# A change to a kernel

A Trainium2 kernel in raw Bass. Each change is traced through the code before it is run; then its result is given, and at the end why.

## The inputs

From the reference program:

~~~python
D_MODEL = 1024
BATCH = 1
SEQ = 1024
DEPTH = 1
DEC_BATCH = 8
DEC_SEQ = 4
PAST_LEN = 8192
PAGE_SIZE = 128
POOL_WIDTH = D_MODEL // 2
POOL_WINDOWS = (2, 4, 8, 16)
N_POOL_GROUPS = len(POOL_WINDOWS)
POOL_GROUP = POOL_WIDTH // N_POOL_GROUPS
POOL_PAD = max(POOL_WINDOWS) - 1
N_HEADS = 8
N_KV_HEADS = 2
HEAD_DIM = 64
GQA_GROUP = N_HEADS // N_KV_HEADS
ATTN_WIDTH = N_HEADS * HEAD_DIM
WINDOW = 128
ATTN_BLOCK = 128
D_FF = 4 * D_MODEL
RMS_EPS = 1e-6
NEG_INF = -1e30
IN_SIZES = (POOL_WIDTH, ATTN_WIDTH, N_KV_HEADS * HEAD_DIM, N_KV_HEADS * HEAD_DIM, D_MODEL, D_MODEL)
IN_SPLITS = tuple(int(s) for s in np.cumsum(IN_SIZES)[:-1])
IN_WIDTH = int(sum(IN_SIZES))
kernel_name = "hybrid_pool_swa_gated_decoder_step"
_drawn_inputs = setup_inputs
def setup_inputs(seed: int = 0) -> dict:
    key = jax.random.key(seed)
    ks = jax.random.split(key, 24)
    f32 = jnp.float32
    nrm = lambda k, shape, s: jax.random.normal(k, shape, f32) * s
    return {
        "x_prompt": nrm(ks[0], (BATCH, SEQ, D_MODEL), 1.0),
        "x_sample": nrm(ks[1], (DEC_BATCH, DEC_SEQ, D_MODEL), 1.0),
        "cache_k": nrm(ks[2], (DEPTH, DEC_BATCH, WINDOW, N_KV_HEADS, HEAD_DIM), 1.0),
        "cache_v": nrm(ks[3], (DEPTH, DEC_BATCH, WINDOW, N_KV_HEADS, HEAD_DIM), 1.0),
        "state_pool": nrm(ks[4], (DEPTH, DEC_BATCH, POOL_PAD, POOL_WIDTH), 1.0),
        "c_prompt": nrm(ks[5], (BATCH, D_MODEL), 1.0),
        "c_sample": nrm(ks[6], (DEC_BATCH, D_MODEL), 1.0),
        "w_ada": nrm(ks[7], (DEPTH, D_MODEL, 6 * D_MODEL), 0.5 * D_MODEL ** -0.5),
        "b_ada": nrm(ks[8], (DEPTH, 6 * D_MODEL), 0.01),
        "norm1_g": 1.0 + nrm(ks[9], (DEPTH, D_MODEL), 0.05),
        "w_in": nrm(ks[10], (DEPTH, D_MODEL, IN_WIDTH), D_MODEL ** -0.5),
        "w_pool": nrm(ks[11], (DEPTH, N_POOL_GROUPS, POOL_GROUP, POOL_GROUP), POOL_GROUP ** -0.5),
        "pool_scale": 1.0 + nrm(ks[12], (DEPTH, POOL_WIDTH), 0.1),
        "attn_sinks": nrm(ks[13], (DEPTH, N_HEADS), 1.0),
        "w_a": nrm(ks[14], (DEPTH, POOL_WIDTH, D_MODEL), POOL_WIDTH ** -0.5),
        "w_b": nrm(ks[15], (DEPTH, ATTN_WIDTH, D_MODEL), ATTN_WIDTH ** -0.5),
        "w_out": nrm(ks[16], (DEPTH, D_MODEL, D_MODEL), D_MODEL ** -0.5),
        "norm2_g": 1.0 + nrm(ks[17], (DEPTH, D_MODEL), 0.05),
        "w_up": nrm(ks[18], (DEPTH, D_MODEL, D_FF), D_MODEL ** -0.5),
        "w_down": nrm(ks[19], (DEPTH, D_FF, D_MODEL), D_FF ** -0.5),
        "final_g": 1.0 + nrm(ks[20], (D_MODEL,), 0.05),
    }
def setup_inputs(seed=0):
    import zlib
    import numpy as np
    out = dict(_drawn_inputs(seed))
    spreads = {}
    factors = {'b_ada': 3.522, 'pool_scale': 3.581, 'attn_sinks': 8.0, 'norm2_g': 2.732}
    for name, (base, spread) in spreads.items():
        noise = np.random.default_rng([zlib.crc32(name.encode()), seed]).standard_normal(out[name].shape)
        drawn = base * np.exp(spread * noise) if base else spread * noise
        out[name] = __import__('jax').numpy.asarray(drawn.astype(out[name].dtype))
    for name, factor in factors.items():
        out[name] = (out[name] * factor).astype(out[name].dtype)
    return out
~~~

## The kernel

This version passes the check below. Parts that the changes do not touch are left out, as marked.

~~~python
import concourse.bass as bass
from concourse import mybir
from contextlib import ExitStack
F32 = mybir.dt.float32
F32R = mybir.dt.float32r
ALU = mybir.AluOpType
ACT = mybir.ActivationFunctionType
AX = mybir.AxisListType
P = 128
D = 1024
DK = D // P
TP = 1024
NB, NT = 8, 4
TS = NB * NT
T = TP + TS
# ... lines 16 to 30 left out
EPS = 1e-6
# ... lines 32 to 41 left out
HB = T // 4
SB = 88
# ... lines 44 to 50 left out
STEPS = [(u[0], s, i) for s, u in enumerate(UNITS) for i in range(4 if u[0] == "plain" else 7)]
N_UP = len(STEPS)
STEPS += [("down", g, i, q) for g in range(2) for i in range(7) for q in range(4)]
N_STEPS = len(STEPS)
FIRST = [STEPS.index((u[0], s, 0)) for s, u in enumerate(UNITS)]
DOWN = {st[1:]: n for n, st in enumerate(STEPS) if st[0] == "down"}
# ... lines 57 to 59 left out
TURNS = [(n, toks(n)) for n in range(N_STEPS - 4)] + [(n, (tok,)) for tok in range(2) for n in range(N_STEPS - 4, N_STEPS)]
# ... lines 61 to 63 left out
DOWN_RAW = [(n, w) for n in range(N_UP, N_STEPS) for w in (("11",), ("21", "22"), ("11",), ("12",), ("11", "21"), ("12",), ("22",))[STEPS[n][2]]]
# ... lines 65 to 71 left out
SPLIT = {m: [n for n in range(3, N_STEPS) if split_at(n) == m] for m in range(N_STEPS)}
SUMMED = {m: [n for n in SUM_NO if summed_at(n) == m] for m in range(N_STEPS)}
def released(r, down):
# ... lines 75 to 81 left out
    if kind == "plain":
        n += ("11", "12", "21", "22").index(w)
# ... lines 84 to 87 left out
    return "lo", n, n - 3
D_AT_STEP = {N_UP - 3: ((0, 0), (0, 1)), N_UP - 2: ((0, 2), (0, 3))}
for kk in range(1, 14):
    D_AT_STEP[N_UP + 4 * (kk - 1) + 1] = ((kk, 0), (kk, 1))
    D_AT_STEP[N_UP + 4 * (kk - 1) + 2] = ((kk, 2), (kk, 3))
# ... lines 93 to 99 stand in the diff
    return 3 if W_AB <= u < W_O else 1
REST_SLOT = (0, 1, 0, 1, 0, 1, 1, 1)
REST_AT = {2: 0, 4: 1, 6: 2, 8: 3, 10: 4, 12: 5, 15: 6, 18: 7}
def rest_landed(n):
    return 16 * REST_SLOT[:n + 1].count(REST_SLOT[n])
# ... lines 105 to 119 left out
def wait(eng, sem, value):
    if value > 0:
        eng.wait_ge(sem, value)
class Chain:
    def __init__(self, eng, sem):
        self.eng, self.sem, self.k = eng, sem, 0
    def step(self, ins):
        self.k += 1
        ins.then_inc(self.sem, 1)
        self.eng.wait_ge(self.sem, self.k)
class Banks:
    def __init__(self):
        self.n, self.of = [0] * 8, {}
    def take(self, bank, name):
        n = self.n[bank]
        self.n[bank] += 1
        self.of[name] = (bank, n)
        return n
def hybrid_decoder_step(nc, a, outs):
    y_p, y_s, nk_p, nv_p, npool_p, nk_s, nv_s, npool_s = outs
    ctx = ExitStack()
    with ctx:
        def sem(name):
            return ctx.enter_context(nc.semaphore(name))
# ... lines 144 to 146 left out
        def at(name, offset, shape, dt=F32):
            size = 4
            for s in shape[1:]:
                size *= s
            assert offset % 32 == 0 and offset + size <= arena_bytes, (name, offset, size)
            return nc.alloc_sbuf_tensor_at(name, shape, dt, offset=arena_at + offset)
        ROW = 4 * T
        RA, RB, RC, RD = 0, 8 * ROW, 16 * ROW, 32 * ROW
# ... lines 155 to 170 left out
        ident = small("ident", [P, P])
        ones = small("ones", [P, P])
# ... lines 173 to 175 left out
        half = small("half", [P, 9])
# ... lines 177 to 179 left out
        m_ffn = m
# ... lines 181 to 198 left out
        sq_x = at("sq_x", m_pool + ROW, [P, D])
# ... lines 200 to 206 left out
        HB4 = 4 * HB
        RF = RD + 4 * ROW + 16384
        st = at("st", m_ffn, [P, 7, 2, HB])
        acc2 = at("acc2", m_ffn + 2 * HB4, [P, 2 * HB])
        x_res = at("x_res", m_ffn + 4 * HB4, [P, 4, HB])
        sq_t = at("sq_t", m_ffn + 10 * HB4, [P, 2, HB])
# ... lines 213 to 218 stand in the diff
        RR = RF + 4096 + 4 * HB4
        up_raw = [at(f"up_raw{k}", RR + 2048 * k, [P, 4, P]) for k in range(6)]
        m1_t = at("m1_t", RR + 12288, [P, 2, HB])
        m5_t = at("m5_t", RR + 12288 + 2 * HB4, [P, 2, HB])
        R2 = [at(f"R2{k}", RR + 12288 + 2 * HB4 * k, [P, 2 * HB]) for k in range(2)]
# ... lines 224 to 230 left out
        x1 = at("x1", RA, [P, DK, T])
        X_AT = [[RB + 14 * ROW * tok + 2 * ROW * ((x + tok) % 7) for x in range(7)] for tok in range(2)]
# ... lines 233 to 244 left out
        y_out = [at(f"y_out{q}", X_AT[q // 2][T3] + 4096 * (q % 2), [P, D]) for q in range(4)]
# ... lines 246 to 298 left out
        psum = ctx.enter_context(nc.psum_tensor("psum", [P, 8, 512], F32))
# ... lines 300 to 303 left out
        free = [sem(f"free{b}") for b in range(8)]
# ... lines 305 to 331 left out
        s_done, b_hi_done, b_lo_done, half_done = sem("s_done"), sem("b_hi_done"), sem("b_lo_done"), sem("half_done")
        c_done, x_done, t_done = sem("c_done"), sem("x_done"), sem("t_done")
        st_sent = [sem(f"st_sent{k}") for k in range(3)]
        d_in, dh_done, dl_done = [[sem(f"d_in{k}_{tok}") for tok in range(2)] for k in range(2)], sem("dh_done"), sem("dl_done")
        x2_done = sem("x2_done")
# ... lines 337 to 342 stand in the diff
        last_of = {}
        def cols(t):
            return slice(TC[t], TC[t] + TW[t])
        def weights(u):
            if u == 0:
# ... lines 348 to 382 left out
        def y_landed(y):
            return 16 * sum(1 + (Y[m] == (1, 1, 2)) for m in range(y % 4, y + 1, 4))
# ... lines 385 to 396 left out
        def _(pe):
            mm = nc.tensor.matmul
# ... lines 399 to 402 left out
            def tile(name, bank, t, u, xhi, xlo, ks=range(DK)):
                whi, wlo = weights(u)
                wait(pe, free[bank], take(bank, name))
# ... lines 406 to 409 left out
            def turn_vectors():
# ... lines 411 to 415 left out
                nc.tensor.transpose(psum[:, 3, P:P + 68], v_row[0:68, :], ident[0:68, 0:68]).then_inc(ready[3], 1)
# ... lines 417 to 422 left out
            def spread(g):
                wait(pe, free[g], take(g, ("R", g)))
# ... lines 425 to 430 left out
            for b in range(BLK + 1):
                rows = P if b < BLK else TS
                pe.wait_ge(x_land[b], 16)
                for hf in range(2):
                    bank = 4 + 2 * (b % 2) + hf
                    wait(pe, free[bank], take(bank, ("x", b, hf)))
# ... lines 437 to 444 left out
            def ada_rows(name, slot):
                wait(pe, free[6], take(6, name))
# ... lines 447 to 450 left out
            def copied(name):
                b, n = turn[name]
                pe.wait_ge(free[b], n + 1)
            def ada_turn(name, s, rows):
                copied(rows)
                wait(pe, free[7], take(7, name))
                nc.tensor.transpose(psum[:, 7, 0:P], ada_row[:, s, :], ident[:, :]).then_inc(ready[7], 1)
# ... lines 458 to 466 left out
            for k in range(DK):
                if k in (1, 2, 4):
                    pair_rows(k // 2 + 1)
                for s in range(2):
# ... lines 471 to 475 left out
                    for t in range(3):
                        if k == 0:
                            wait(pe, free[3 * s + t], take(3 * s + t, ("z", s, t)))
# ... lines 479 to 484 left out
            def sample_turns():
                for hf in range(2):
                    wait(pe, free[3 + hf], take(3 + hf, ("kc", hf)))
# ... lines 488 to 545 left out
            def turn_values(i):
                wait(pe, free[7], take(7, ("v", i)))
                nc.tensor.transpose(psum[:, 7, 0:P], z[:, VZ, i * P:(i + 1) * P], ident[:, :]).then_inc(ready[7], 1)
            def scores(i):
                k0 = P if i == 0 else 0
                pe.wait_ge(qk_lo_done, i + 1)
                for c in range(G):
                    for step in range(3):
                        for kv in range(NKV):
                            bank = 3 + 2 * kv + c // 2
                            if c % 2 == 0 and step == 0:
                                wait(pe, free[bank], take(bank, ("s", i, kv, c // 2)))
# ... lines 558 to 563 left out
            def turn_probs(i, kv):
                pe.wait_ge(p_done, 2 * i + kv + 1)
                for kk in ([1] if i == 0 else [0, 1]):
                    bank = 3 + 2 * kv + kk
                    wait(pe, free[bank], take(bank, ("pt", i, kv, kk)))
# ... lines 569 to 571 left out
            def weigh(i):
# ... lines 573 to 576 left out
                wait(pe, free[7], take(7, ("o", i)))
# ... lines 578 to 582 left out
            def pool_map(g):
                pe.wait_ge(w_lo_done, W_P + 1)
                pe.wait_ge(d_lo_done, g + 1)
                for t in range(3):
                    wait(pe, free[t], take(t, ("pool", g, t)))
                    mm3(psum[:, t, 0:TW[t]], wp_hi[:, g, :], wp_lo[:, g, :], d_hi[:, cols(t)], d_lo[:, cols(t)], True, True).then_inc(ready[t], 1)
            for i in range(BLK):
# ... lines 590 to 605 left out
                if i == 5:
                    pe.wait_ge(tail_done, 1)
                    wait(pe, free[3], take(3, "pool_last"))
# ... lines 609 to 611 left out
                    wait(pe, free[4], take(4, "pool_tail"))
# ... lines 613 to 615 left out
            for j in range(N_AB):
# ... lines 617 to 619 left out
                if j == 0:
                    for b0, xhi, xlo, c0 in ((0, a_hi, a_lo, 0), (3, o_hi, o_lo, 4)):
                        for k in range(4):
                            pe.wait_ge(s_lo_done, c0 + k + 1)
                            for t in range(3):
                                if k == 0:
                                    wait(pe, free[b0 + t], take(b0 + t, ("ab", j, b0 // 3, t)))
# ... lines 627 to 634 left out
            def token_sums(tok):
                pe.wait_ge(acc_done, 16 * tok + 16)
                wait(pe, free[6], take(6, ("ss2", tok)))
# ... lines 638 to 640 left out
            def spread2(tok):
                pe.wait_ge(diag2_done, tok + 1)
                for n in range(2):
                    wait(pe, free[7 - n], take(7 - n, ("R2", tok, n)))
                    mm(psum[:, 7 - n, 0:HB], ones[0:SB, :], diag2[0:SB, 3 * n:3 * n + 3, :], start=True, stop=True).then_inc(ready[7 - n], 1)
            for tok in range(2):
                for j in range(DK):
# ... lines 648 to 654 left out
                    for n in range(2):
# ... lines 656 to 658 left out
                        wait(pe, free[bank], take(bank, ("o", tok, j, n)))
# ... lines 660 to 665 left out
            def pair(b, name):
                wait(pe, free[b], take(b, name))
                if b not in used_pairs:
                    used_pairs.add(b)
                    wait(pe, free[b + 1], banks.n[b + 1])
            def turn_back(y, b):
                tok, n, r = Y[y]
                c0 = 2 * HB * tok + HB * n + SB * r
                pair(b, ("y", y))
# ... lines 675 to 680 stand in the diff
                kind, i = STEPS[n][0], STEPS[n][2]
                hi, lo = operand(n)
                pe.wait_ge(b_lo_done, n + 1)
                if kind == "plain":
                    if i % 2 == 0:
                        bank = (bank + 2) % 6
                        pair(bank, ("f", n + 1, 0))
                    for m, x in enumerate(((X11, X12), (X21, X22))[i % 2]):
                        if x not in at_hand:
                            at_hand.add(x)
                            pe.wait_ge(h2_done, H2_H.index((0, x)) + 1)
# ... lines 692 to 694 left out
                else:
                    late = kind == "down" and STEPS[n][1] == 1 and i >= 5
                    bank = (bank + 2) % (4 if late else 8)
                    pair(bank, ("f", n, ts[0]))
                    for m, tok in enumerate(ts):
                        if kind == "up":
                            if (tok, i) not in at_hand:
                                at_hand.add((tok, i))
                                pe.wait_ge(h2_done, H2_H.index((tok, i)) + 1)
# ... lines 704 to 716 left out
                if e in Y_AT:
                    y = Y_AT.index(e)
                    if y == 0:
                        pe.wait_ge(x2_done, 1)
# ... lines 721 to 729 stand in the diff
            def there(name):
                bank, n = turn[name]
                act.wait_ge(ready[bank], n + 1)
                return free[bank]
            def freed(name):
                bank, n = turn[name]
                act.wait_ge(free[bank], n + 1)
            def f(t):
                return t.bitcast(F32)
            def y_square(y):
                there(("y", y))
                wait(act, yss_done, y)
# ... lines 742 to 747 stand in the diff
                    there(last_of[held_before(u)])
                fn(weights(u)[0][:, 0:(NG if u == W_P else DK), :], w_raw[u % 2][:, 0:(NG if u == W_P else DK), :], ACT.Copy).then_inc(w_hi_done, 1)
            act.dma_start(c_row[0:1, :], a["c_prompt"]).then_inc(c_in, 16)
            act.dma_start(c_row[1:NC, :], a["c_sample"]).then_inc(c_in, 16)
# ... lines 752 to 755 left out
            for g in range(G):
                act.dma_start(sink_s[g * TS:(g + 1) * TS, :], a["attn_sinks"][0].rearrange("(v g) -> g v", g=G)[g].partition_broadcast(TS), allow_slow_non_contiguous=True).then_inc(tab_in, 16)
# ... lines 758 to 760 left out
            def vector_copies():
                act.wait_ge(const_done, 4)
                cv_free = there("cv")
                fn(c_pad[:, :, 0:NC], psum[:, 3, 0:P].rearrange("p (j c) -> p j c", c=16)[:, :, 0:NC], ACT.Copy).then_inc(pad_done, 1)
                fn(vec[:, :], psum[:, 3, P:P + 68], ACT.Copy).then_inc(cv_free, 1)
                state_free = there("state")
                fn(pool_s[:, :, :, 0:PAD], psum[:, 2, 0:480].rearrange("p (g b r) -> p g b r", g=NG, b=NB), ACT.Copy).then_inc(state_free, 1)
            def x_copy(b):
                n = P if b < BLK else TS
                for hf in range(2):
                    done = there(("x", b, hf))
                    fn(xT[:, 4 * hf:4 * hf + 4, b * P:b * P + n], psum[:, 4 + 2 * (b % 2) + hf, :].rearrange("p (j c) -> p j c", c=P)[:, :, 0:n], ACT.Copy).then_inc(done, 1)
            def r_copy(g):
                done = there(("R", g))
                fn(R[:, cols(g)], psum[:, g, 0:TW[g]], ACT.Copy).then_inc(done, 1)
            def row_copy(name, s, before):
# ... lines 777 to 779 left out
                fn(ada_row[:, s, :], psum[:, 6, 0:P], ACT.Copy).then_inc(done, 1)
# ... lines 781 to 800 left out
            def z_copy(u, t):
                done = there(("z", u, t))
                fn(z[:, Z_ROW[u], cols(t)], psum[:, turn["z", u, t][0], 0:TW[t]], ACT.Copy).then_inc(done, 1)
# ... lines 804 to 813 left out
            for u in range(2, N_Z):
# ... lines 815 to 819 left out
                for t in range(3):
# ... lines 821 to 824 left out
                    if i == 12:
                        there(("kc", 0))
                        there(("kc", 1))
                        fn(ks_hi[:, 0:NB * WIN].rearrange("p (b k) -> p b k", b=2), psum[:, 3:5, :], ACT.Copy).then_inc(ks_hi_done, 1)
                        fn(ks_hi[:, NB * WIN:SK], z[:, KZ, TP:T], ACT.Copy).then_inc(ks_hi_done, 1)
                        done = there("kv")
                        fn(kv_out[:, 0:256], psum[:, 5, 0:256], ACT.Copy).then_inc(kv_copied, 1)
                        fn(kv_out[0:TS, 256:512], psum[0:TS, 5, 256:512], ACT.Copy).then_inc(done, 1)
                    if i in (16, 18):
                        sample_exp((i - 16) // 2)
                    if i in (19, 21):
# ... lines 836 to 840 left out
                        fn(pst_hi[:, 0:NB, :].rearrange("p (b k) c -> p b (k c)", b=2), psum[:, 4:6, :], ACT.Copy).then_inc(pst_hi_done, 1)
                        there(("st", kv, 2))
                        fn(pst_hi[0:TS, NB, :], psum[0:TS, 3, 0:P], ACT.Copy).then_inc(pst_hi_done, 1)
                    if i in (20, 22):
# ... lines 845 to 847 left out
                        fn(z[h, Q0:Q0 + G, TP:T], psum[h, 6, 0:P].rearrange("p (c t) -> p c t", c=G), ACT.Copy).then_inc(done, 1)
                    z_copy(u, t)
            def gate_copy(i, which, t):
                done = there(("g", W_G + 2 * i + which, t))
                wait(act, g_saved[which], 16 * i)
                fn(g_out[:, which, cols(t)], psum[:, t, 0:TW[t]], ACT.Copy).then_inc(done, 1)
# ... lines 854 to 859 left out
            def pt_copy(i, kv):
# ... lines 861 to 863 left out
                for kk in range(kk0, 2):
                    done = there(("pt", i, kv, kk))
                    fn(pT[:, kv, kk, :], psum[:, 3 + 2 * kv + kk, :], ACT.Copy).then_inc(done, 1)
            for i in range(BLK):
# ... lines 868 to 870 left out
                fn(v_tok[:, i % 2, :], psum[:, 7, 0:P], ACT.Copy).then_inc(done, 1)
# ... lines 872 to 877 left out
                if 1 <= i < 5:
                    for t in range(3):
                        done = there(("pool", i - 1, t))
                        fn(z[:, U0 + i - 1, cols(t)], psum[:, t, 0:TW[t]], ACT.Identity, scale=vec[:, NMOD + 2 * DK + i - 1:NMOD + 2 * DK + i]).then_inc(done, 1)
                if i < 4:
                    act.wait_ge(pool_done, i + 1)
                    act.wait_ge(sent_kv, 16 * 18)
                    fn(d_hi[:, :], z[:, U0 + i, :], ACT.Copy).then_inc(d_hi_done, 1)
# ... lines 886 to 890 left out
                fn(z[:, Q0:Q0 + G, i * P:(i + 1) * P], psum[:, 7, :].rearrange("p (c t) -> p c t", c=G), ACT.Copy).then_inc(done, 1)
# ... lines 892 to 903 left out
            for k in range(4):
                fn(a_hi[:, k, :], z[:, U0 + k, :], ACT.Copy).then_inc(s_hi_done, 1)
            freed(("o", BLK - 1))
            for k in range(4):
                fn(o_hi[:, k, :], z[:, Q0 + k, :], ACT.Copy).then_inc(s_hi_done, 1)
# ... lines 909 to 921 left out
            def h2_act(what, tok, x):
# ... lines 923 to 931 left out
                else:
                    if x in (X11, X12, X21, X22):
                        act.wait_ge(n2_raw, H2_X.index((tok, x)) + 1)
                    else:
                        act.wait_ge(n2_t, H2_T.index((tok, x)) + 1)
                    if x == T3:
                        act.wait_ge(n2_t, H2_T.index((tok, T3)) + 1)
                        if tok == 0:
                            act.wait_ge(h2_done, H2_H.index((0, X12)) + 1)
                    if tok and x == X22:
                        act.wait_ge(h2s_done, 1)
                    fn(xh[tok][x][:, :, :], xr[tok][x][:, :, :], ACT.Copy).then_inc(n2_hi, 1)
            def r2_copy(tok):
                for n in range(2):
                    done = there(("R2", tok, n))
                    fn(R2[tok][:, HB * n:HB * n + HB], psum[:, 7 - n, 0:HB], ACT.Copy).then_inc(done, 1)
            def block_hi(n):
# ... lines 949 to 956 left out
                fn(operand(n)[0][:, :, :], place[:, 0:k, :], ACT.Copy, scale=-1.0 if STEPS[n][0] != "plain" and STEPS[n][2] == 6 else 1.0).then_inc(b_hi_done, 1)
            for tok in range(2):
                for j in range(DK):
                    u = W_O + DK * tok + j
                    if u + 1 == W_O + DK:
                        for b in range(6):
                            act.wait_ge(free[b], turn["ab", N_AB - 1, b // 3, b % 3][1] + 1)
# ... lines 964 to 968 left out
                    for n in range(2):
                        m = 16 * tok + 2 * j + n
                        freed(("o", tok, j, n))
                        wait(act, acc_done, m - 1)
                        fn(sq_t[:, m % 2, :], x1[:, j, blk(tok, n)], ACT.Square).then_inc(sq_done, 1)
# ... lines 974 to 979 left out
            def square_relu(x, done):
                act_chain.step(fn(x, x, ACT.Relu))
                fn(x, x, ACT.Square).then_inc(done, 1)
# ... lines 983 to 987 left out
            def d_high(kk, k):
                tok, ks = k // 2, slice(4 * (k % 2), 4 * (k % 2) + 4)
                act.wait_ge(d_in[kk % 2][tok], 16 * (kk // 2 + 1))
                fn(dh[kk % 2][tok][:, ks, :], dr[kk % 2][tok][:, ks, :], ACT.Copy).then_inc(dh_done, 1)
            for e, (n, ts) in enumerate(TURNS):
# ... lines 993 to 1007 left out
                if kind == "plain" and i % 2:
# ... lines 1009 to 1011 left out
                    for k in ((1,), (2, 0))[i // 2]:
                        wait(act, st_sent[k], stored(v))
                    if i == 1:
                        wait(act, st_sent[0], stored(v))
# ... lines 1016 to 1018 left out
                    fn(c, c, ACT.Square).then_inc(x_done, 1)
                    fn(d, d, ACT.Square).then_inc(x_done, 1)
                if kind == "up":
                    p = turn["f", n, ts[0]][0]
                    p = psum[:, p:p + len(ts), 0:HB]
                    if i < 2:
# ... lines 1025 to 1030 left out
                        fn((m1_t, m5_t)[i][:, sl, :], p, ACT.Copy).then_inc(done, 1)
# ... lines 1032 to 1035 left out
                if kind == "down" and i == 0:
                    q = STEPS[n][3]
                    done = there(("f", n, 0))
                    if v:
                        freed(("f", DOWN[0, 5, q], 0))
                    bank, _ = turn["f", n, 0]
                    fn(u_down[:, q, :, :], psum[:, bank:bank + 2, 0:HB], ACT.Copy).then_inc(done, 1)
                if n == 2:
                    r2_copy(1)
                for what in F2_ACT.get(n, ()):
                    h2_act(*what)
# ... lines 1047 to 1056 stand in the diff
            ch = Chain(dve, dve_c)
            def f(t):
                return t.bitcast(F32)
            def there(name):
                bank, n = turn[name]
                dve.wait_ge(ready[bank], n + 1)
                return free[bank]
            def freed(name):
                bank, n = turn[name]
                dve.wait_ge(free[bank], n + 1)
# ... lines 1067 to 1072 left out
            tt(c_sil[0:NC, :], c_sil[0:NC, :], c_row[0:NC, :], ALU.mult).then_inc(c_silu, 1)
            def square(b):
                n = P if b < BLK else TS
                dve.wait_ge(x_land[b], 16)
                wait(dve, x_sq, b)
                nc.vector.tensor_tensor_reduce(out=sq_x[0:n, :], in0=x_in[b][0:n, :], in1=x_in[b][0:n, :], scale=1.0, scalar=0.0,
                                               op0=ALU.mult, op1=ALU.add, accum_out=ssq[0:n, b:b + 1]).then_inc(x_sq, 1)
            def mean(g):
                n = 3 if g < 2 else 2
                dve.wait_ge(x_sq, 3 * g + 3)
                last = ts_(rms[:, 3 * g:3 * g + n], ssq[:, 3 * g:3 * g + n], 1.0 / D, EPS, ALU.mult, ALU.add)
                if g == 2:
                    last = ts_(rms[0:TS, BLK:BLK + 1], ssq[0:TS, BLK:BLK + 1], 1.0 / D, EPS, ALU.mult, ALU.add)
# ... lines 1086 to 1102 left out
            def pair_add(p):
# ... lines 1104 to 1108 left out
                dve.wait_ge(done, turn["turned", p][1] + 1)
# ... lines 1110 to 1112 left out
            def rest_add(n):
# ... lines 1114 to 1116 left out
                dve.wait_ge(done, turn["rturned", n][1] + 1)
            def norm(j):
                wait(dve, h_done, j - 1)
                stt(nrm[:, j % 2, :], xT[:, j, 0:TP], gain1[:, j, 0:1], R[:, 0:TP], ALU.mult, ALU.mult).then_inc(n_tmp, 1)
            def norm_lo(j):
                dve.wait_ge(n_hi, j + 1)
                stt(h_lo[:, j, 0:TP], nrm[:, j % 2, :], mod[:, j, 0:1], f(h_hi[:, j, 0:TP]), ALU.add, ALU.subtract).then_inc(h_done, 1)
# ... lines 1124 to 1142 left out
            def pool_group(g):
# ... lines 1144 to 1163 left out
                stt(us, cur_s[:, :, PAD:PAD + NT], 1.0 / w, us, ALU.mult, ALU.subtract).then_inc(pool_done, 1)
                dve.wait_ge(pool_done, g + 1)
            def sample_soft(kv):
                for t in range(3):
                    done = there(("ss", kv, t))
                    bank, n = turn["ss", kv, t]
                    stt(ps[:, kv, cols(t)], psum[:, bank, 0:TW[t]], SCALE, bias_s[:, kv, cols(t)], ALU.mult, ALU.add).then_inc(done, 1)
# ... lines 1171 to 1176 left out
            def sample_norm(kv):
# ... lines 1178 to 1180 left out
                ts_(ps[:, kv, :], ps[:, kv, :], rden[:, kv, 0:1], None, ALU.mult).then_inc(ss_p, 1)
# ... lines 1182 to 1414 left out
            def down_product(n, g, i, q, ts):
# ... lines 1416 to 1418 left out
                wait(dve, dve_c, ch.k)
# ... lines 1420 to 1459 left out
            def y_rms(y):
                dve.wait_ge(yss_done, y + 1)
                ts_(fin_r[0:SB, y % 4, :], fin_ss[0:SB, y % 4, :], 1.0 / D, EPS, ALU.mult, ALU.add).then_inc(yms_done, 1)
            def y_block(y):
                bank, _ = turn["y", y]
                dve.wait_ge(yr_done, y + 1)
                if y == 0:
                    dve.wait_ge(fg_in, 16)
                if y >= 4:
                    dve.wait_ge(y_sent[y % 4], y_landed(y - 4))
                stt(y_out[y % 4][0:SB, 0:512], psum[0:SB, bank, :], fin_ss[0:SB, y % 4, :], fin_g[0:SB, 0:512], ALU.mult, ALU.mult)
                stt(y_out[y % 4][0:SB, 512:1024], psum[0:SB, bank + 1, :], fin_ss[0:SB, y % 4, :], fin_g[0:SB, 512:1024], ALU.mult, ALU.mult).then_inc(free[bank], 1)
                freed(("y", y))
                dve.engine_nop().then_inc(y_done, 1)
            for e, (n, ts) in enumerate(TURNS):
                kind, v, i = STEPS[n][:3]
                quarters = D_AT_STEP.get(n, ()) if e < N_STEPS else ()
# ... lines 1477 to 1479 left out
                if e < N_STEPS:
# ... lines 1481 to 1500 left out
                        d_low(kk, k)
                for y in range(9):
                    if e == Y_AT[y] + 1:
                        y_block(y)
# ... lines 1505 to 1514 stand in the diff
            cp = nc.gpsimd.tensor_copy
            ch = Chain(pool, pool_c)
            def f(t):
                return t.bitcast(F32)
            def there(name):
                bank, n = turn[name]
                pool.wait_ge(ready[bank], n + 1)
            def freed(name):
                bank, n = turn[name]
                pool.wait_ge(free[bank], n + 1)
            ch.step(nc.gpsimd.memset(ident[:, :], 0.0))
            nc.gpsimd.affine_select(out=ident[:, :], in_=ident[:, :], compare_op=ALU.not_equal, fill=1.0, base=0, pattern=[[-1, P]],
                                    channel_multiplier=1).then_inc(const_done, 1)
            nc.gpsimd.memset(c_pad[:, :, :], 0.0).then_inc(const_done, 1)
            nc.gpsimd.memset(ones[:, :], 1.0).then_inc(const_done, 1)
            nc.gpsimd.memset(half[:, :], -0.5).then_inc(const_done, 1)
            pool.wait_ge(const_done, 4)
            def powers(g, done):
                n = 3 if g < 2 else 2
                last = tt(ssq[:, 3 * g:3 * g + n], rms[:, 3 * g:3 * g + n], half[:, 0:n], ALU.pow)
                if g == 2:
                    last = tt(ssq[0:TS, BLK:BLK + 1], rms[0:TS, BLK:BLK + 1], half[0:TS, 0:1], ALU.pow)
# ... lines 1537 to 1565 left out
            ch.step(cp(vs_hi[:, :, :], vc[:, :, :]))
            tt(vs_lo[:, :, :], vc[:, :, :], f(vs_hi[:, :, :]), ALU.subtract).then_inc(vs_done, 1)
            for i in range(BLK):
# ... lines 1569 to 1572 left out
                cp(q_hi[:, :, :], z[:, Q0:Q0 + G, blk])
                cp(k_hi[:, blk], z[:, KZ, blk]).then_inc(qk_hi_done, 1)
# ... lines 1575 to 1578 left out
            def powers2(tok):
                freed(("ss2", tok))
                tt(ssq[0:SB, 0:6], rms[0:SB, 0:6], half[0:SB, 0:6], ALU.pow).then_inc(rms2_done, 1)
            def h2_samples():
# ... lines 1583 to 1586 left out
                ch.step(tt(smp_t[:, :, :, :], x1[:, :, TP:T].rearrange("p j (b t) -> p j b t", t=NT), g, ALU.mult))
                ch.step(tt(flat, flat, R2[1][:, 2 * HB - TS:2 * HB].unsqueeze(1).to_broadcast([P, DK, TS]), ALU.mult))
                ch.step(tt(smp_t[:, :, :, :], smp_t[:, :, :, :], mod[:, 3 * DK:4 * DK, 1:NC].unsqueeze(3).to_broadcast([P, DK, NB, NT]), ALU.add))
                cp(xr[1][X12][:, :, HB - TS:HB], flat[:, 0:4, :])
                ch.step(cp(xr[1][X22][:, :, HB - TS:HB], flat[:, 4:8, :]))
                nc.gpsimd.engine_nop().then_inc(h2s_done, 1)
# ... lines 1593 to 1598 stand in the diff
                    for n in range(2):
                        m = 16 * tok + 2 * j + n
                        pool.wait_ge(sq_done, m + 1)
                        wait(pool, acc_done, m - 1)
                        b = slice(HB * n, HB * n + HB)
                        if j == 0:
                            if tok and n == 0:
                                there(("ss2", 0))
                            cp(acc2[:, b], sq_t[:, m % 2, :]).then_inc(acc_done, 1)
# ... lines 1608 to 1613 left out
            def t_sum(v, x):
# ... lines 1615 to 1619 left out
                if x in (T2, T4):
                    pool.wait_ge(t_done, 4 * v + order.index(x))
                a, b = {T1: (st_12, st[:, X11]), T3: (st[:, X22], st_12), T2: (st[:, X22], st[:, T1]), T4: (st[:, T2], st[:, X21])}[x]
                tt(st[:, x][:, sl, :], a[:, sl, :], b[:, sl, :], ALU.subtract).then_inc(t_done, 1)
            for e, (n, ts) in enumerate(TURNS):
# ... lines 1625 to 1627 left out
                if kind == "up" and i == 6:
                    t_sum(v, T3)
                last_unit = v - 1 if kind != "down" else N_UNITS - 1
                if (i == 0 if kind != "down" else n == N_UP) and last_unit >= 0:
                    for x in (T3, T2) if UNITS[last_unit][0] == "plain" else (T1, T2):
# ... lines 1633 to 1640 stand in the diff
                bank, n = turn[name]
                sp.wait_ge(ready[bank], n + 1)
            def freed(name):
                bank, n = turn[name]
                sp.wait_ge(free[bank], n + 1)
# ... lines 1646 to 1652 left out
            def load_unit(u):
                raw, done = w_raw[u % 2], w_in[u % 2]
                wait(sp, w_lo_done, u - 1)
# ... lines 1656 to 1663 left out
                elif u < W_AB:
                    i, which = (u - W_G) // 2, (u - W_G) % 2
                    whole(u, w_in_d[:, z0 + which * D + i * P:z0 + which * D + (i + 1) * P])
# ... lines 1667 to 1677 left out
            def load_pair(p):
                if p >= 2:
                    there(("row", p - 2))
                for kind in range(2):
                    sp.dma_start(ada_p[p % 2][:, :, kind * 2 * P:(kind + 1) * 2 * P], ada_cols(slice(kind * D + 2 * p * P, kind * D + (2 * p + 2) * P))).then_inc(ada_in[p % 2], 16)
            def load_rest(n):
                before = [m for m in range(n) if REST_SLOT[m] == REST_SLOT[n]]
                there(("rest", before[-1]) if before else ("row", 2 + n))
                sp.dma_start(ada_p[REST_SLOT[n]][:, :, :], ada_cols(slice(2 * D + 4 * n * P, 2 * D + (4 * n + 4) * P))).then_inc(ada_rest[REST_SLOT[n]], 16)
# ... lines 1687 to 1817 left out
            for e, (n, ts) in enumerate(TURNS):
# ... lines 1819 to 1835 left out
                    if at_step > n - 1:
                        break
                    load_down(k)
                    down_loads += 1
                if kind == "down" and e < N_STEPS and (n - N_UP) % 4 == 0 and 2 <= (n - N_UP) // 4 + 1 < 14:
# ... lines 1841 to 1850 stand in the diff
                    sp.dma_start(y_p[0, c0:TP, :], y_out[y % 4][0:TP - c0, :]).then_inc(y_sent[y % 4], 16)
                    sp.dma_start(y_s.rearrange("b t d -> (b t) d"), y_out[y % 4][TP - c0:SB, :]).then_inc(y_sent[y % 4], 16)
            for k in range(4):
                sp.wait_ge(y_sent[k], y_landed(8 + k))
            sp.wait_ge(sent, 16 * 4)
            sp.wait_ge(sent_kv, 16 * 18)
_INS = ["x_prompt", "x_sample", "cache_k", "cache_v", "state_pool", "c_prompt", "c_sample", "w_ada", "b_ada", "norm1_g", "w_in", "w_pool",
        "pool_scale", "attn_sinks", "w_a", "w_b", "w_out", "norm2_g", "w_up", "w_down", "final_g"]
_OUTS = [(1, TP, D), (NB, NT, D), (1, 1, WIN, NKV, HD), (1, 1, WIN, NKV, HD), (1, 1, PAD, PW),
# ... lines 1860 to 1893 left out
~~~

## The check

Each version is built for the chip and then run in the instruction-level simulator with its race detector on. The run must end, and the outputs must be finite and agree with the reference within bounds. A version can fail by a data race, a semaphore race, a deadlock, NaN or inf, wrong values, a read of memory that it has not written, or a refusal by the build. The simulator fills memory that was never written with NaN and refuses most reads of bytes that still belong to an earlier tile.

## Change 1, to the kernel above

~~~diff
--- before.py
+++ after.py
@@ -93,7 +93,9 @@
 def stored(v):
     return 16 * sum(len(u[2]) for u in UNITS[:v])
 Y = [(tok, 1, r) for tok in range(2) for r in range(3)] + [(tok, 0, r) for tok in range(2) for r in range(3)]
-Y_AT = [len(TURNS) - 1 - k for k in (10, 9, 8, 6, 4, 3, 2, 1, 0)]
+Y_AT = [len(TURNS) - 1 - k for k in (10, 9, 8, 7, 6, 5, 3, 2, 1)]
+ROW_AT = {len(TURNS) - 1 - k: j for k, j in ((11, 0), (10, 2), (9, 4), (8, 6), (3, 1), (2, 3), (1, 5))}
+ROWS = [0, 2, 4, 6, 1, 3, 5, 7]
 def unit_dmas(u):
     if 2 <= u < 6:
         return 2
@@ -213,6 +215,13 @@
         diag2 = at("diag2", m_ffn + 12 * HB4, [P, 6, SB])
         fin_g = at("fin_g", m_ffn, [P, D])
         y_sq = at("y_sq", m_ffn + 4096, [P, D])
+        row_sq = at("row_sq", m_ffn + 8192, [P, 2, HB])
+        row_acc = at("row_acc", m_ffn + 8192 + 2 * HB4, [P, HB])
+        fin_col = at("fin_col", m_ffn + 8192 + 3 * HB4, [P, DK])
+        last_ss = at("last_ss", m_ffn + 8224 + 3 * HB4, [P, 3])
+        last_ms = at("last_ms", m_ffn + 8256 + 3 * HB4, [P, 3])
+        last_r = at("last_r", m_ffn + 8288 + 3 * HB4, [P, 3])
+        row7 = at("row7", m_ffn + 8320 + 3 * HB4, [P, HB])
         s_sum = [at(f"s_sum{k}", RF + 2048 * k, [P, 4, P]) for k in range(2)]
         u_up = at("u_up", RF + 4096, [P, 2, HB])
         st_12 = at("st_12", RF + 4096 + 2 * HB4, [P, 2, HB])
@@ -337,6 +346,10 @@
         yss_done, yms_done, yr_done, y_done, fg_in = (
             sem("yss_done"), sem("yms_done"), sem("yr_done"), sem("y_done"), sem("fg_in"))
         y_sent = [sem(f"y_sent{k}") for k in range(4)]
+        row_sq_done, row_acc_done, row_g_done, row7_in, fc_in = (
+            sem("row_sq_done"), sem("row_acc_done"), sem("row_g_done"), sem("row7_in"), sem("fc_in"))
+        lss_done, lms_done, lr_done, turned_done, ly_done = (
+            sem("lss_done"), sem("lms_done"), sem("lr_done"), sem("turned_done"), sem("ly_done"))
         act_c, dve_c, pool_c = sem("act_chain"), sem("dve_chain"), sem("pool_chain")
         banks = Banks()
         take, turn = banks.take, banks.of
@@ -675,6 +688,9 @@
                 for j in range(DK):
                     last = nc.tensor.transpose(psum[0:SB, b + j // 4, j % 4 * P:(j % 4 + 1) * P], x1[:, j, c0:c0 + SB], ident[:, :])
                 last.then_inc(ready[b], 1)
+            def turn_row(r, j, b):
+                x = row7[:, SB * r:SB * r + SB] if j == 7 else x1[:, j, 2 * HB + SB * r:2 * HB + SB * r + SB]
+                return nc.tensor.transpose(psum[0:SB, b, j % 4 * P:(j % 4 + 1) * P], x, ident[:, :])
             at_hand = set()
             bank = 0
             for e, (n, ts) in enumerate(TURNS):
@@ -721,9 +737,33 @@
                     if y == 6:
                         copied(("f", N_STEPS - 1, 0))
                     turn_back(y, 4 + 2 * (y % 2))
-            copied(("f", N_STEPS - 1, 1))
-            for y in range(9, 12):
-                turn_back(y, 4 + 2 * (y % 2))
+                if e == len(TURNS) - 2:
+                    for r in range(3):
+                        if r == 0:
+                            pair(6, "last_a")
+                            pe.wait_ge(row_g_done, 6)
+                        for j in range(4):
+                            turn_row(r, j, (6, 7, 1)[r])
+            for r in range(3):
+                if r == 0:
+                    pair(4, "last_b")
+                    pe.wait_ge(row_g_done, 7)
+                for j in range(4, 7):
+                    turn_row(r, j, (4, 5, 3)[r])
+            ss_bank = 2 - bank
+            wait(pe, free[ss_bank], take(ss_bank, "last_ss"))
+            pe.wait_ge(row_acc_done, 7)
+            for r in range(3):
+                last = mm(psum[0:SB, ss_bank, r:r + 1], row_acc[:, r * SB:(r + 1) * SB], ones[:, 0:1], start=True, stop=True)
+            last.then_inc(lss_done, 1)
+            pe.wait_ge(row_sq_done, 8)
+            wait(pe, free[bank], take(bank, "last_ss7"))
+            for r in range(3):
+                last = mm(psum[0:SB, bank, r:r + 1], row_sq[:, 1, r * SB:(r + 1) * SB], ones[:, 0:1], start=True, stop=True)
+            last.then_inc(lss_done, 1)
+            pe.wait_ge(row7_in, 1)
+            for r in range(3):
+                turn_row(r, 7, (4, 5, 3)[r]).then_inc(turned_done, 1)
         @block.scalar
         def _(act):
             fn = nc.scalar.activation
@@ -742,6 +782,19 @@
                 wait(act, y_done, y - 3)
                 bank, _ = turn["y", y]
                 fn(y_sq[0:SB, :], psum[0:SB, bank:bank + 2, :], ACT.Square, accum_out=fin_ss[0:SB, y % 4, :]).then_inc(yss_done, 1)
+            def row_square(j):
+                k = ROWS.index(j)
+                if j % 2 == 0:
+                    freed(("f", DOWN[1, 5, j // 2], 0))
+                else:
+                    freed(("f", DOWN[1, 6, j // 2], 1))
+                wait(act, row_acc_done, k - 1)
+                x = x1[:, j, 2 * HB:3 * HB]
+                fn(row_sq[:, k % 2, :], x, ACT.Square).then_inc(row_sq_done, 1)
+                if j == 0:
+                    act.wait_ge(fc_in, 16)
+                if j != 7:
+                    fn(x, x, ACT.Copy, scale=fin_col[:, j:j + 1]).then_inc(row_g_done, 1)
             def split_hi(u):
                 act.wait_ge(w_in[u % 2], landed(u))
                 if held_before(u) is not None:
@@ -1047,10 +1100,17 @@
                 if n >= N_UP:
                     for kk, k in quarters[1:]:
                         d_high(kk, k)
+                if e in ROW_AT:
+                    row_square(ROW_AT[e])
                 if e in Y_AT:
                     y_square(Y_AT.index(e))
-            for y in range(9, 12):
-                y_square(y)
+            row_square(7)
+            for r in range(3):
+                act.wait_ge(turned_done, r + 1)
+                if r == 0:
+                    act.wait_ge(lr_done, 1)
+                act.wait_ge(y_sent[(9 + r) % 4], y_landed(5 + r))
+                fn(y_out[(9 + r) % 4][0:SB, 0:512], psum[0:SB, (6, 7, 1)[r], :], ACT.Copy, scale=last_r[0:SB, r:r + 1]).then_inc(ly_done, 1)
         @block.vector
         def _(dve):
             tt, ts_, stt = nc.vector.tensor_tensor, nc.vector.tensor_scalar, nc.vector.scalar_tensor_tensor
@@ -1505,10 +1565,21 @@
                 for y in range(9):
                     if e == Y_AT[y]:
                         y_rms(y)
-            for y in range(8, 12):
-                if y > 8:
-                    y_rms(y)
-                y_block(y)
+                if e == len(TURNS) - 1:
+                    dve.wait_ge(fc_in, 16)
+            freed(("f", N_STEPS - 1, 1))
+            ts_(row7[:, :], x1[:, 7, 2 * HB:3 * HB], fin_col[:, 7:8], None, ALU.mult).then_inc(row7_in, 1)
+            ss_bank, ss7_bank = turn["last_ss"][0], turn["last_ss7"][0]
+            dve.wait_ge(lss_done, 1)
+            ch.step(ts_(last_ms[0:SB, :], psum[0:SB, ss_bank, 0:3], 1.0 / D, EPS, ALU.mult, ALU.add))
+            dve.wait_ge(lss_done, 2)
+            stt(last_ss[0:SB, :], psum[0:SB, ss7_bank, 0:3], 1.0 / D, last_ms[0:SB, :], ALU.mult, ALU.add).then_inc(lms_done, 1)
+            for r in range(3):
+                dve.wait_ge(turned_done, r + 1)
+                if r == 0:
+                    dve.wait_ge(lr_done, 1)
+                dve.wait_ge(y_sent[(9 + r) % 4], y_landed(5 + r))
+                ts_(y_out[(9 + r) % 4][0:SB, 512:1024], psum[0:SB, (4, 5, 3)[r], :], last_r[0:SB, r:r + 1], None, ALU.mult).then_inc(y_done, 1)
         @block.gpsimd
         def _(pool):
             tt = nc.gpsimd.tensor_tensor
@@ -1593,6 +1664,13 @@
             def y_power(y):
                 pool.wait_ge(yms_done, y + 1)
                 tt(fin_ss[0:SB, y % 4, :], fin_r[0:SB, y % 4, :], half[0:SB, 0:1], ALU.pow).then_inc(yr_done, 1)
+            def add_row(k):
+                pool.wait_ge(row_sq_done, k + 1)
+                wait(pool, row_acc_done, k)
+                if k == 0:
+                    cp(row_acc[:, :], row_sq[:, 0, :]).then_inc(row_acc_done, 1)
+                else:
+                    tt(row_acc[:, :], row_acc[:, :], row_sq[:, k % 2, :], ALU.add).then_inc(row_acc_done, 1)
             pool.wait_ge(sent, 16 * 4)
             for tok in range(2):
                 for j in range(DK):
@@ -1633,8 +1711,13 @@
                         t_sum(last_unit, x)
                 if (i == 1 if kind != "down" else n == N_UP + 1) and last_unit >= 0:
                     t_sum(last_unit, T4)
-            for y in range(12):
-                y_power(y)
+            for e in range(len(TURNS)):
+                if e in ROW_AT:
+                    add_row(ROWS.index(ROW_AT[e]))
+                if e in Y_AT:
+                    y_power(Y_AT.index(e))
+            pool.wait_ge(lms_done, 1)
+            tt(last_r[0:SB, :], last_ss[0:SB, :], half[0:SB, 0:3], ALU.pow).then_inc(lr_done, 1)
         @block.sync
         def _(sp):
             def there(name):
@@ -1841,10 +1924,13 @@
                     load_x((n - N_UP) // 4 + 1)
                 if n == DOWN[1, 0, 0]:
                     sp.dma_start(fin_g[:, :], a["final_g"].partition_broadcast(P)).then_inc(fg_in, 16)
+                    sp.dma_start(fin_col[:, :], a["final_g"].rearrange("(j p) -> p j", p=P), allow_slow_non_contiguous=True).then_inc(fc_in, 16)
             for y in range(12):
                 tok, m, r = Y[y]
                 c0 = 2 * HB * tok + HB * m + SB * r
                 sp.wait_ge(y_done, y + 1)
+                if y >= 9:
+                    sp.wait_ge(ly_done, y - 8)
                 if c0 + SB <= TP:
                     sp.dma_start(y_p[0, c0:c0 + SB, :], y_out[y % 4][0:SB, :]).then_inc(y_sent[y % 4], 16)
                 else:
~~~

### Trace

1. The hunks in order.
- Constants: Y_AT moves; ROW_AT and ROWS are new.
- SBUF: row_sq, row_acc, fin_col, last_ss, last_ms, last_r, row7 from m_ffn+8192.
- Ten new semaphores.
- PE: turn_row; the tail writes banks 6, 7, 1, then 4, 5, 3, with sums into `2 - bank` and `bank`.
- ScalarE: row_square, its ROW_AT calls, tail copies into y_out[...][0:512].
- VectorE: row7, last_ms, last_ss, y_out[...][512:1024].
- GpSimd: add_row, y_power inside a turn loop, last_r.
- SP: the fin_col load and a wait on ly_done.

2. Numbers. HB = 264, HB4 = 1056, L = len(TURNS). TURNS ends with eight single-token turns. L-8..L-5 are tok 0 of steps N-4..N-1 (down, 1, 6, q = 0..3) and L-4..L-1 are tok 1. Turns L-12..L-9 are (down, 1, 5, q). Y_AT gives y0..y5 at L-11..L-6 and y6, y7, y8 at L-4, L-3, L-2. ROW_AT gives rows 0, 2, 4, 6 at L-12..L-9 and rows 1, 3, 5 at L-4, L-3, L-2.

3. Layout. row_sq spans 8192..10304, row_acc ..11360, fin_col ..11392, the three small tiles sit at 11392, 11424 and 11456, and row7 spans 11488..12544. All offsets are multiples of 32 and the tiles are disjoint, ending below diag2 at 12672. They overlay x_res (4224..8448) and sq_t (10560..12672). sq_t belongs to the w_out phase, long before DOWN[1,0,0]. Does the fin_col load meet st? st is 7·2·1056 = 14784 bytes, so fin_col lies in st[:, 5] (10560..12672). The load follows fin_g's on SP with no wait of its own. The stores of st (st_sent) and SP's waits before that point are left out, so this stays open.

4. Late banks. `bank = (bank + 2) % (4 if late else 8)` makes late turns alternate between 0 and 2, with bank+1 holding the second token. Call the bank of turn L-1 b. Then L-2 and L-4 used 2-b and L-3 used b. In the printed up case ScalarE reads banks `p:p + len(ts)`, one bank for a single-token turn. The matmul lines for down are left out.

5. Banks 6 and 7 at e = L-2. y8 goes to bank 4+0 = 4, and y7 (bank 6, turn L-3) is the last user of 6. `pair(6, "last_a")` waits on free[6] for the count through y7. y_block(7) runs on VectorE at e = Y_AT[7]+1 = L-2 and raises free[6] after reading both 6 and 7. It needs yr_done ≥ 8 from y_power(7). On GpSimd that follows add_row(4), y_power(6) and add_row(5), which need rows 1 and 3, freed at L-4 and L-3. All of these precede the PE wait, so no cycle forms.

6. `pe.wait_ge(row_g_done, 6)`. Increments come in the order 0, 2, 4, 6, 1, 3, 5. Six covers rows 0..3, which are the j that turn_row reads here. Seven covers rows 4..6. Row 3 needs freed(f, DOWN[1,6,1], 1), turn L-3, already issued by PE. Row 5 needs turn L-2, which is issued before the seven-wait. Both values match the rows read.

7. Bank 1 at L-2 and bank 3 after the loop have no free wait of their own. Their last matmul writers are the two-token turns L-10 and L-9. The VectorE readers of those run before the product of L-3, whose completion row_g_done ≥ 6 implies through `freed` on ScalarE. L-9's pair was also retaken at L-7 behind free[bank]. Both banks are therefore ordered, provided single-token turns leave bank+1 alone.

8. pair(4, "last_b") waits for y_block(8) at VectorE e = L-1. Neither "last_a" nor "last_b" is ever freed, and nobody waits on them. ss_bank = 2-b waits for the free of L-2. `take(bank, "last_ss7")` waits for the free of L-1. These counts are reachable, since "last_ss" is in the other bank.

9. The removed `copied(("f", N_STEPS - 1, 1))` guarded x1 row 7. It is replaced by VectorE's `freed(("f", N_STEPS - 1, 1))` before row7, with row7_in to PE, and by ScalarE's freed(DOWN[1,6,3], 1) in row_square(7). Row 7 is only read by both engines.

10. row_square in place. `fn(row_sq..., x, Square)` reads x and the ScalarE instruction `fn(x, x, Copy, scale=fin_col)` after it rewrites it with no wait for the Square between. The Trainium skill, page "PSUM — Partial Sum Buffer", gives ScalarE a strict FIFO queue. The page "VectorE: DVE Perf Modes" measures same-engine read-after-write as unsafe, and on write-after-read the Trainium skill does not say. The hazard is possible and is not closed by any printed line. Other readers of x1 columns 528..792 include the removed y9..11 and earlier residual adds.

11. row_sq slots. Write k into slot k%2 waits for row_acc_done ≥ k-1, meaning add_row(k-2) finished reading that slot. For k=7 the value is 6, and add_row(5) read slot 1. add_row(k) waits for row_sq_done ≥ k+1 and row_acc_done ≥ k. PE waits for 7 (rows through k=6), then row_sq_done ≥ 8 for slot 1. The sum covers all eight rows of unscaled x.

12. row_sq k=0 at L-12 overlaps x_res bytes 8192..8448, the end of x_res[:, 3]. y_sq already overlays x_res from L-11, but this write comes one turn earlier, behind only freed(DOWN[1,5,0]). The x_res readers are left out. The printed `x2_done` wait at y0 guards PE's turn_back, so y_square is behind it and row_square(0) is not. If x_res[:, 3] is read at a q=3 turn of i ≤ 4, VectorE order to L-12 covers it. A read at L-9 would find bytes that row_square(0) has already overwritten.

13. Tail arithmetic. last_ms = ssA/D + eps, last_ss = ss7/D + last_ms behind ch.step, and the power uses half = -0.5. Each stt has one PSUM input, GpSimd touches SBUF only, and transposes write fp32. The N=1 fp32 matmuls write disjoint columns with start=True and nothing accumulates.

14. Tail bank collisions. VectorE reads bank 4 after turned_done ≥ 1 while PE writes 5 and 3. ScalarE reads 6, 7, 1 and VectorE reads 4, 5, 3. Banks 0 and 2 are read after lss_done 1 and 2. The turned_done increment on a later transpose covers earlier ones, as the page "TensorE: Matmul & The Clock Gate" has matmuls finishing in program order.

15. Outputs. Slots 1, 2, 3 wait for y_landed(5) = 48 (y1, y5 with two DMAs), y_landed(6) = 32 and y_landed(7) = 32. y_done reaches 9 after y_block(8) and 12 after the tail. ly_done reaches 3, and SP waits y-8 = 1..3. All totals agree.

16. Weighing. No fault is certain from the printed lines. The possible ones rank as the write-after-read on x in step 10, the overlay on x_res in step 12, and the fin_col load over st. The riskiest new access that closes is the transposes into banks 1 and 3, ordered by `pe.wait_ge(row_g_done, 6)`. The forecast is a pass, with a data race as the main alternative.

Verdict before the run: it passes the check (chance of passing: 57 in 100).

### Result

The version passed the check. It also gave the right result on a Trainium2 chip.

## Why change 1 passed

A near version failed with a data race:

~~~text
PsumBankConflict: PSUM bank conflict (core 0): DVE READ(psum) and the earlier PE WRITE(psum) both use PSUM bank 2, partitions 0-31, and nothing orders them: the earlier instruction is PE instruction #9724 and engine DVE is only synchronized with PE instructions through #9721.
Prior Instruction I-10938 :  PE Matmult out=[dt.float32@psum_set+1030:[[4096, 88], [1, 1]]] in=[dt.float32@ones_57_set:[[128, 128], [1, 1]], dt.float32@row_sq_95_set+440:[[528, 128], [1, 88]]] start_tensor_calc=True stop_tensor_calc=True tile_size=(128, 128) tile_position=(0, 0)  update:S[lss_done]++1
[cut]
~~~

From that version to this one:

~~~diff
--- before.py
+++ after.py
@@ -758,6 +758,7 @@
             last.then_inc(lss_done, 1)
             pe.wait_ge(row_sq_done, 8)
+            wait(pe, free[bank], take(bank, "last_ss7"))
             for r in range(3):
-                last = mm(psum[0:SB, ss_bank, 4 + r:5 + r], row_sq[:, 1, r * SB:(r + 1) * SB], ones[:, 0:1], start=True, stop=True)
+                last = mm(psum[0:SB, bank, r:r + 1], row_sq[:, 1, r * SB:(r + 1) * SB], ones[:, 0:1], start=True, stop=True)
             last.then_inc(lss_done, 1)
             pe.wait_ge(row7_in, 1)
@@ -1569,9 +1570,9 @@
             freed(("f", N_STEPS - 1, 1))
             ts_(row7[:, :], x1[:, 7, 2 * HB:3 * HB], fin_col[:, 7:8], None, ALU.mult).then_inc(row7_in, 1)
-            ss_bank = turn["last_ss"][0]
+            ss_bank, ss7_bank = turn["last_ss"][0], turn["last_ss7"][0]
             dve.wait_ge(lss_done, 1)
             ch.step(ts_(last_ms[0:SB, :], psum[0:SB, ss_bank, 0:3], 1.0 / D, EPS, ALU.mult, ALU.add))
             dve.wait_ge(lss_done, 2)
-            stt(last_ss[0:SB, :], psum[0:SB, ss_bank, 4:7], 1.0 / D, last_ms[0:SB, :], ALU.mult, ALU.add).then_inc(lms_done, 1)
+            stt(last_ss[0:SB, :], psum[0:SB, ss7_bank, 0:3], 1.0 / D, last_ms[0:SB, :], ALU.mult, ALU.add).then_inc(lms_done, 1)
             for r in range(3):
                 dve.wait_ge(turned_done, r + 1)
~~~

The tightest place is the pair of token sums in the tail. VectorE reads `psum[0:SB, ss_bank, 0:3]` after only `dve.wait_ge(lss_done, 1)`, while TensorE goes on to the row-7 sums once `row_sq_done` reaches 8. Nothing makes those three matmuls wait for that read, so they must land in another bank. They do: `mm(psum[0:SB, bank, r:r + 1], row_sq[:, 1, ...` writes `bank`, and `ss_bank = 2 - bank` is the other of 0 and 2. `wait(pe, free[bank], take(bank, "last_ss7"))` holds them until the last turn's product has left that bank.

The near version wrote `psum[0:SB, ss_bank, 4 + r:5 + r]`, the same bank at other columns. The message matches this. I-10938 reads `row_sq_95_set+440` (264 + 2·88, slot 1, r = 2), writes `psum_set+1030` (2·512 + 6, bank 2, column 6) and raises `lss_done`. VectorE is synchronized through #9721 only, three instructions before #9724. The message is cut before it names the read, but the code fixes it: `last_ms` is the only VectorE read of `ss_bank` between `dve.wait_ge(lss_done, 1)` and `dve.wait_ge(lss_done, 2)`.

The rule comes from the Trainium skill, "PSUM — Partial Sum Buffer": two engines in one bank and quadrant collide even on disjoint columns, and the message applies the same rule. The near version on a chip: not run.

The trace in hindsight. The forecast was right. Steps 8 and 14 held the deciding facts: "last_ss" in the other bank, and "Banks 0 and 2 are read after lss_done 1 and 2". The pairing is the reverse of step 14's word order: the message puts `ss_bank` at 2, so bank 2 is read after 1 and bank 0 after 2. Neither step tested VectorE's `last_ms` read against the row-7 matmuls, and step 16 ranked banks 1 and 3 as riskiest instead. Steps 3, 7 and 12 rested on left-out lines (the `st` stores, single-token matmuls, `x_res` readers). The race detector's pass settles these for the check. The chip run gave the right result; it is one run and does not establish an ordering rule for step 10.

To carry over. When a change splits one sum into two matmul groups, another engine reads the first group at an earlier semaphore value and nothing makes the second group wait for that read, check that the second group writes a different PSUM bank (or quadrant), taken behind its free wait; other columns of the same bank and quadrant still collide.
